# A change to a kernel

A Trainium2 kernel in Tile. Each change is traced through the code before it is run; then its result is given, and at the end why.

## The inputs

From the reference program:

~~~python
D_MODEL = 2048
BATCH = 1
SEQ = 256
DEPTH = 1
MLA_HEADS = 16
Q_LORA_RANK = 512
KV_LORA_RANK = 512
QK_NOPE_DIM = 128
QK_ROPE_DIM = 64
V_HEAD_DIM = 128
ROPE_THETA = 10000.0
Q_BLOCK = 128
SSD_EXPAND = 2
SSD_D_INNER = SSD_EXPAND * D_MODEL
SSD_HEAD_DIM = 64
SSD_HEADS = SSD_D_INNER // SSD_HEAD_DIM
SSD_GROUPS = 8
SSD_STATE = 128
SSD_CONV = 5
SSD_CHUNK = 128
SSD_CONV_DIM = SSD_D_INNER + 2 * SSD_GROUPS * SSD_STATE
FFN_DIM = 5632
FFN_CONV = 3
EPS = 1e-6
IN_WIDTHS = (Q_LORA_RANK, KV_LORA_RANK, QK_ROPE_DIM,
             SSD_D_INNER, SSD_CONV_DIM, SSD_HEADS, SSD_HEADS,
             D_MODEL, D_MODEL)
IN_DIM = sum(IN_WIDTHS)
IN_SPLITS = [int(v) for v in np.cumsum(IN_WIDTHS)[:-1]]
kernel_name = "bidir_hybrid_mla_ssd_convffn"
~~~

The reference program's inputs, by name, type and shape:

~~~text
x: float32 [1, 256, 2048]
positions: int32 [1, 256]
norm_mix_w: float32 [1, 2048]
w_in: float32 [1, 2048, 15552]
q_norm_w: float32 [1, 512]
w_uq: float32 [1, 512, 3072]
kv_norm_w: float32 [1, 512]
w_ukv: float32 [1, 512, 4096]
w_o_attn: float32 [1, 2048, 2048]
ssd_conv_w: float32 [1, 5, 6144]
ssd_conv_b: float32 [1, 6144]
a_log_fwd: float32 [1, 64]
a_log_bwd: float32 [1, 64]
dt_bias_fwd: float32 [1, 64]
dt_bias_bwd: float32 [1, 64]
ssd_d: float32 [1, 64]
ssd_norm_w: float32 [1, 4096]
w_o_ssd: float32 [1, 4096, 2048]
w_out: float32 [1, 2048, 2048]
norm_ffn_w: float32 [1, 2048]
ffn_w_up: float32 [1, 2048, 11264]
ffn_conv_w: float32 [1, 3, 11264]
ffn_conv_b: float32 [1, 11264]
ffn_w_down: float32 [1, 5632, 2048]
norm_final_w: float32 [2048]
~~~

## The kernel

This version passes the check below. Parts that the changes do not touch are left out, as marked.

~~~python
import numpy as np
from contextlib import ExitStack
import concourse.bass as bass
import concourse.tile as tile
from concourse import mybir
from concourse._compat import with_exitstack
F32 = mybir.dt.float32
F32R = mybir.dt.float32r
I32 = mybir.dt.int32
AF = mybir.ActivationFunctionType
ALU = mybir.AluOpType
AX = mybir.AxisListType
P = 128
S = 256
D = 2048
KD = D // P
H_MLA = 16
G = 8
NFF = 44
EPS = 1e-6
QSCALE = (128 + 64) ** -0.5
_VEC = [("nmix", 16), ("qn", 4), ("kvn", 4), ("cw", 240), ("cb", 48), ("dtb", 1), ("alog", 1),
        ("dsk", 32), ("ssdn", 32), ("nffn", 16), ("fcw", 264), ("fcb", 88), ("nfin", 16)]
VOFF, _o = {}, 0
for _n, _k in _VEC:
    VOFF[_n] = _o
    _o += _k
NVEC = _o
C_ID, C_U, C_L, C_INVF, C_SGN = 0, 128, 256, 384, 385
NCONST = 386
TURN = (6.283203125, -1.7821788787841797e-05, 3.968374318722162e-09)
TURN12 = (-0.10137939453125, 2.629893454530935e-05)
TURN22 = (0.21441650390625, 1.3605068146772245e-05)
GS_IN = [(1, 0)] * 6 + [(1, 1), (1, 1)]
class Job:
    def __init__(self, src, nb, mm, evac):
        self.src, self.nb, self.mm, self.evac = src, nb, mm, evac
        self.sides, self.post = [], []
        self.whole = None
# ... lines 40 to 46 stand in the diff
@with_exitstack
def tile_bidir_hybrid_layer(ctx: ExitStack, tc, xT, pos, vec, cst, w_in, w_r, w_v, w_qk, w_oa,
                            w_os, w_out, w_up, w_dn, out, RAWB=3, HB=5, NPG=29, NP1=18):
    nc = tc.nc
    cp = ctx.enter_context(tc.tile_pool(name="cp", bufs=1))
    wp = ctx.enter_context(tc.tile_pool(name="wp", bufs=1))
    pp = ctx.enter_context(tc.tile_pool(name="pp", bufs=1))
    gps = ctx.enter_context(tc.tile_pool(name="gps", bufs=4, space=bass.MemoryType.PSUM))
    sps = ctx.enter_context(tc.tile_pool(name="sps", bufs=4, space=bass.MemoryType.PSUM))
    dr = ctx.enter_context(tc.tile_pool(name="dr", bufs=1, space=bass.MemoryType.DRAM))
    act, dve, pe = nc.scalar, nc.vector, nc.tensor
    def page(shape, dt=F32, name="pg"):
        return pp.tile(shape, dt, tag="pg", bufs=NPG, name=name)
    def p1(shape=(P, S), dt=F32, name="p1"):
        return pp.tile(list(shape), dt, tag="p1", bufs=NP1, name=name)
    def gpsum(shape):
        return gps.tile(shape, F32, tag="g", name="g")
    def spsum(shape):
        return sps.tile(shape, F32, tag="s", name="s")
    def f32(ap):
        return ap.bitcast(F32)
    V = cp.tile([P, NVEC], F32, name="V")
    CT = cp.tile([P, NCONST], F32, name="CT")
    nc.scalar.dma_start(V[:, :16], vec[:, :16])
    xpg = []
    def load_x(q):
        t = page([P, 4, S], name=f"x{q}")
        nc.sync.dma_start(t, xT[:, 4 * q:4 * q + 4, :])
        xpg.append(t)
# ... lines 76 to 79 left out
    def vcol(name, i=0):
        o = VOFF[name] + i
        return V[:, o:o + 1]
    ident, U, L = (CT[:, o:o + P] for o in (C_ID, C_U, C_L))
    jobs = []
    raws = {}
    halves = []
    def load(i):
        if i >= len(jobs) or i in raws:
            return
        j = jobs[i]
        t = wp.tile([P, 16, P], F32, tag="raw", bufs=RAWB, name="raw")
        raws[i] = t
        if i == 0:
            for h in range(2):
                load_x(2 * h)
                nc.sync.dma_start(t[:, 8 * h:8 * h + 8, :], j.src[:, 8 * h:8 * h + 8, :])
                load_x(2 * h + 1)
# ... lines 98 to 103 stand in the diff
            tq = t.rearrange("p (m k) c -> p m k c", m=4)
            for m, src in enumerate(j.src):
                nc.sync.dma_start(tq[:, m], src)
        else:
            nc.sync.dma_start(t[:, :j.nb, :], j.src)
    hl = {}
    hptr = [0]
    def hilo(wh, wl, v):
        act.activation(wh, v, AF.Copy)
        dve.tensor_sub(wl, v, f32(wh))
    sums = {}
    def split_seven(i, h, wh, wl):
        r = raws[i].rearrange("p (m k) c -> p m k c", m=8)
        B11, B12, B21, B22 = r[:, :4, 0, :], r[:, 4:, 0, :], r[:, :4, 1, :], r[:, 4:, 1, :]
        if h == 0:
            vh, vl = (w.rearrange("p (k m) c -> p m k c", k=2) for w in (wh, wl))
            hilo(vh, vl, r[:, :4])
            t = sums[i] = page([P, 2, 4, P], name="T13")
            dve.tensor_add(t[:, 0], B11, B12)
            dve.tensor_add(t[:, 1], B22, B12)
        elif h == 1:
            t = sums.pop(i)
            vh, vl = (w.rearrange("p (k m) c -> p k m c", k=2) for w in (wh, wl))
            hilo(vh, vl, t)
            dve.tensor_add(B12, t[:, 0], B22)
            dve.tensor_add(B21, B12, B21)
        elif h == 2:
            hilo(wh[:, :4, :], wl[:, :4, :], B22)
# ... lines 132 to 144 stand in the diff
            if jobs[i].wide:
                r = raws[i].rearrange("p (m k) c -> p m k c", m=8)[:, 4 * h:4 * h + 4]
                vh, vl = (w.rearrange("p (k m) c -> p m k c", k=2) for w in (wh, wl))
            elif jobs[i].quad:
                r = raws[i].rearrange("p (m k) c -> p m k c", m=4)[:, :, 2 * h:2 * h + 2, :]
                vh, vl = (w.rearrange("p (k m) c -> p m k c", k=2) for w in (wh, wl))
            else:
                r = raws[i][:, 8 * h:8 * h + nb, :]
                vh, vl = wh[:, :nb, :], wl[:, :nb, :]
            act.activation(vh, r, AF.Copy)
            dve.tensor_sub(vl, r, f32(vh))
            hl[hptr[0]] = (wh, wl)
            hptr[0] += 1
    def mm3(ps, wH, wL, xH, xL, first, last):
        pe.matmul(ps, lhsT=wH, rhs=xH, start=first, stop=False)
        pe.matmul(ps, lhsT=wH, rhs=xL, start=False, stop=False)
        pe.matmul(ps, lhsT=wL, rhs=xH, start=False, stop=last)
    def dense(src, nb, get, evac, cell=None, k0=0, ktot=None, merge=True, pool=gpsum):
        cell = {} if cell is None else cell
        ktot = nb if ktot is None else ktot
        def mm(h, n, wh, wl, ks=None):
            if k0 == 0 and h == 0 and "ps" not in cell:
                cell["ps"] = pool([P, 2, S] if merge else [P, S])
            ps = cell["ps"]
            for b in range(n) if ks is None else ks:
                k = k0 + 8 * h + b
                x = get(k)
                if merge:
                    pe.matmul(ps, lhsT=wh[:, b, :], rhs=x, start=k == 0, stop=False)
                else:
                    mm3(ps, wh[:, b, :], wl[:, b, :], x[:, 0, :], x[:, 1, :], k == 0, k == ktot - 1)
        def low(h, n, wl):
            for b in range(n):
                k = k0 + 8 * h + b
                pe.matmul(cell["ps"][:, 0, :], lhsT=wl[:, b, :], rhs=get(k)[:, 0, :], start=False,
                          stop=k == ktot - 1)
        def ev():
            if k0 + nb == ktot:
                evac(cell["ps"])
        j = Job(src, nb, mm, ev)
        if merge:
            j.low = low
        jobs.append(j)
        return j
    def quad(src, q, kt, get, evac):
        cell = {}
        def unit(u):
            def mm(h, n, wh, wl):
                if u == 0 and h == 0:
                    cell["ps"] = [gpsum([P, 512]), gpsum([P, 512])]
                wH, wL = (w.rearrange("p (k m) c -> p k (m c)", k=2) for w in (wh, wl))
                for kk in range(2):
                    k = 4 * u + 2 * h + kk
                    x = get(k)
                    for t in range(2):
                        ts = slice(t * P, (t + 1) * P)
                        ps = cell["ps"][t]
                        pe.matmul(ps, lhsT=x[:, 0, ts], rhs=wH[:, kk, :], start=k == 0, stop=False)
                        pe.matmul(ps, lhsT=x[:, 0, ts], rhs=wL[:, kk, :], start=False, stop=False)
                        pe.matmul(ps, lhsT=x[:, 1, ts], rhs=wH[:, kk, :], start=False, stop=k == kt - 1)
            def ev():
                if 4 * u + 4 == kt:
                    for t in range(2):
                        evac(q, t, cell["ps"][t])
            j = Job([src(4 * q + m)[:, 4 * u:4 * u + 4, :] for m in range(4)], 16, mm, ev)
# ... lines 210 to 212 left out
    def halves_sum(ps, o):
        act.activation(o, ps[:, 1, :], AF.Copy)
# ... lines 215 to 221 left out
    def token_sums(accs):
        ss = [spsum([P, 1]), spsum([P, 1])]
        for i, a in enumerate(accs):
# ... lines 225 to 240 left out
        ps = spsum([P, S])
# ... lines 242 to 245 left out
        ps = spread(diag(rsqrt_tok(token_sums(accs), n)))
# ... lines 247 to 261 left out
    def emit_xsq():
        acc = page([P, 4, S], name="xacc")
        act.activation(acc, xpg[0], AF.Square)
        for q in range(1, 4):
            sq = page([P, 4, S], name="xsq")
# ... lines 267 to 275 left out
        ps = spread(r_x.pop("d"))
# ... lines 277 to 281 left out
    def pair(st, k):
        return st[k // 2][:, :, k % 2, :]
# ... lines 284 to 322 left out
        act.activation(nsinT, a, AF.Sin, scale=-1.0)
        yield act.activation(cosT, a, AF.Sin, scale=0.5)
# ... lines 325 to 328 left out
        for nm in "cs":
# ... lines 330 to 344 left out
    def lat_evac(which, m):
        def ev(ps):
            if m == 0:
                lat[which] = page([P, 4, S], name=which)
                lat[which + "s"] = p1(name=which + "s")
            sq = lat[which + "s"] if m == 0 else p1(name="sq1")
            o = lat[which][:, m, :]
            if len(ps.shape) == 2:
                act.activation(o, ps, AF.Copy)
            else:
                halves_sum(ps, o)
            act.activation(sq, o, AF.Square)
            if m:
                dve.tensor_add(lat[which + "s"], lat[which + "s"], sq)
# ... lines 359 to 370 left out
    def lat_norm2(which, wname):
        ps = spread(lat.pop(which + "d"))
# ... lines 373 to 377 left out
        hi, lo = page([P, 4, S], F32R, name="latH"), page([P, 4, S], F32R, name="latL")
# ... lines 379 to 393 left out
    def dt_softplus():
        v = dts["v"]
        tc.keep_in_program_order(act.activation(nea, vcol("alog"), AF.Exp))
        e, t, t2, o = p1(name="e"), p1(name="t"), p1(name="t2"), p1(name="o")
        tc.keep_in_program_order(act.activation(e, v, AF.Abs))
        act.activation(e, e, AF.Exp, scale=-1.0)
# ... lines 400 to 415 left out
        ps = spsum([P, 2, S])
        for i, nm in enumerate(("dt", "a")):
            for c in range(2):
                pe.transpose(ps[:, i, c * P:(c + 1) * P], dts[nm][:, c * P:(c + 1) * P], ident)
        at = p1((P, 2, P), name="atok")
# ... lines 421 to 424 left out
        at = dts["at"]
        ps = spsum([P, 2, P])
# ... lines 427 to 442 left out
        ps = spsum([P, 2, P])
# ... lines 444 to 465 left out
    def r_job(i):
        hi, lo = lat["qHL"]
        cell = {}
        def mm(h, n, wh, wl):
            ps = gpsum([P, 2, S])
            cell[h] = ps
            for b in range(2):
                for k in range(4):
                    mm3(ps[:, b, :], wh[:, 4 * b + k, :], wl[:, 4 * b + k, :], hi[:, k, :], lo[:, k, :],
                        k == 0, k == 3)
            t = page([P, 2, S], name="rf")
            act.activation(t, ps, AF.Copy)
            cell["f", h] = (t, swapped(t, 2))
        def ev():
            pass
        def ro():
            for h in range(2):
# ... lines 483 to 485 left out
                for j in range(2):
                    s0, s1 = slice(64 * j, 64 * j + 64), slice(64 - 64 * j, 128 - 64 * j)
# ... lines 488 to 493 left out
    def v_job(i):
        hi, lo = lat["kvHL"]
        cell = {}
        def mm(h, n, wh, wl):
            if h == 0:
                cell["ps"] = [gpsum([P, 512]), gpsum([P, 512])]
            wH = wh.rearrange("p (k b) m -> p k (b m)", k=2)
            wL = wl.rearrange("p (k b) m -> p k (b m)", k=2)
            for t in range(2):
                ts = slice(t * P, (t + 1) * P)
                for kk in range(2):
                    k = 2 * h + kk
                    ps = cell["ps"][t]
                    pe.matmul(ps, lhsT=hi[:, k, ts], rhs=wH[:, kk, :], start=k == 0, stop=False)
                    pe.matmul(ps, lhsT=hi[:, k, ts], rhs=wL[:, kk, :], start=False, stop=False)
                    pe.matmul(ps, lhsT=lo[:, k, ts], rhs=wH[:, kk, :], start=False, stop=k == 3)
        def ev():
            vh, vl = page([P, 2, 512], F32R, name="vh"), page([P, 2, 512], F32R, name="vl")
            for t in range(2):
                act.activation(vh[:, t, :], cell["ps"][t], AF.Copy)
                dve.tensor_sub(vl[:, t, :], cell["ps"][t], f32(vh[:, t, :]))
            vv[i] = (vh, vl)
# ... lines 516 to 518 left out
    def qk_job(i):
        def mm(h, n, wh, wl):
            hi, lo = lat["qHL" if h == 0 else "kvHL"]
            ps = gpsum([P, 2, S])
            for b in range(2):
                for k in range(4):
                    mm3(ps[:, b, :], wh[:, 4 * b + k, :], wl[:, 4 * b + k, :], hi[:, k, :], lo[:, k, :],
                        k == 0, k == 3)
            t = page([P, 2, 2, S], F32R, name="qk")
            act.activation(t[:, 0], ps, AF.Copy)
            dve.tensor_sub(t[:, 1], ps, f32(t[:, 0]))
            qk[i, h] = t
# ... lines 531 to 539 left out
        ps = spsum([P, 2, S])
# ... lines 541 to 558 left out
        ps = spsum([P, 2, S])
# ... lines 560 to 570 left out
        ps = spsum([P, S])
# ... lines 572 to 590 left out
    def gate_evac(store):
        def ev(q, t, ps):
            if t == 0:
                store[q] = page([P, 2, 512], name="gate")
            act.activation(store[q][:, t, :], ps, AF.Tanh, scale=0.5)
# ... lines 596 to 610 left out
        act.activation(o, u, AF.Identity, scale=vcol("cw", 2 * 48 + cb), bias=vcol("cb", cb))
# ... lines 612 to 615 left out
    def bc_evac(g, which):
        def ev(ps):
            o = p1(name="bcf")
            conv5(ps, (32 if which == "B" else 40) + g, o)
            hi, lo = p1(dt=F32R, name="bcH"), p1(dt=F32R, name="bcL")
            act.activation(hi, o, AF.Copy)
            dve.tensor_sub(lo, o, f32(hi))
            setattr(grp[g], which, (hi, lo))
        return ev
    def x_evac(g, j):
        def ev(ps):
            if j == 0:
                grp[g].x = page([P, 4, S], name="xs")
            conv5(ps, 4 * g + j, grp[g].x[:, j, :])
        return ev
    def z_evac(g, j):
        def ev(ps):
            if j == 0:
                grp[g].z = page([P, 4, S], name="sz")
            z = grp[g].z[:, j, :]
            halves_sum(ps, z)
            act.activation(z, z, AF.Silu)
# ... lines 638 to 651 left out
        for hh in range(2):
# ... lines 653 to 662 left out
        ps = spsum([P, 2, S])
# ... lines 664 to 698 left out
        px, ps = {}, {}
# ... lines 700 to 726 left out
    def ssd_fin(g, j0):
# ... lines 728 to 732 left out
        else:
            sq = page([P, 2, S], name="sq")
            act.activation(sq, y, AF.Square)
            dve.tensor_add(ssd_ss["a"], ssd_ss["a"], sq)
# ... lines 737 to 740 left out
    def ssd_split(g):
        y = ypg[g]
        for k in range(4):
            act.activation(y[:, k, :], y[:, k, :], AF.Identity, scale=vcol("ssdn", 4 * g + k))
        for b in range(2):
            t = page([P, 2, 2, S], F32R, name="yHL")
            hilo(t[:, 0], t[:, 1], y[:, 2 * b:2 * b + 2, :])
            yHL[2 * g + b] = t
    def sums_of(w, e, o):
        t0, t1 = slice(0, P), slice(P, S)
        W1, R, N4, N2 = w
        dve.tensor_sub(W1, e[..., t1], o[..., t1])
        dve.tensor_sub(R, e[..., t1], e[..., t0])
        dve.tensor_sub(N2, e[..., t0], W1)
        dve.tensor_sub(N4, o[..., t0], N2)
    yS = {}
    def ssd_sums(g):
# ... lines 758 to 760 left out
        hi, lo = page([P, 4, 2, P], F32R, name="ySh"), page([P, 4, 2, P], F32R, name="ySl")
        hilo(hi, lo, w)
        for b in range(2):
            yS[2 * g + b] = hi[:, :, b, :], lo[:, :, b, :]
    SEVEN = ((("M1", "A11"), ("M2", "A12")), (("M5", "W1"), ("M7", "R")), (("M3", "N4"), ("M6", "N2")),
             (("M4", "A22"),))
    def seven_left(pr, st, nm):
        if nm in ("A11", "A12", "A22"):
            k, t = int(nm[2]) - 1, int(nm[1]) - 1
            return [pr[:, i, k, t * P:(t + 1) * P] for i in range(2)]
        i = ("W1", "R", "N4", "N2").index(nm)
        return [a[:, i, :] for a in st]
    def mixed_run(n, order, src, st, sm, cap):
        M, left, res = {}, {}, {}
        for kp, sv in order:
            for nm, c in ([(nm, 1) for hh in SEVEN for nm, _ in hh] if sv
                          else [(nm, 2) for nm in ("M2", "M3", "M4", "P22")]):
                left[nm] = left.get(nm, 0) + 3 * c
        total = dict(left)
        sevens_left = [sum(sv for _, sv in order)]
        def add(nm, aH, aL, bH, bL):
            if nm not in M:
                M[nm] = spsum([P, 512]) if nm in ("M1", "M5", "M6", "M7") else gpsum([P, 512])
            for x, w in ((aH, bH), (aH, bL), (aL, bH)):
                pe.matmul(M[nm], lhsT=x, rhs=w, start=left[nm] == total[nm], stop=left[nm] == 1)
                left[nm] -= 1
        def inner():
            c, v = page([P, 2, 512], name="m15"), page([P, 2, 512], name="vx")
            m1, m5, V, X = c[:, 0, :], c[:, 1, :], v[:, 0, :], v[:, 1, :]
            act.activation(m1, M["M1"], AF.Copy)
            act.activation(m5, M["M5"], AF.Copy)
            dve.tensor_sub(V, M["M6"], m1)
            dve.tensor_add(X, M["M7"], V)
            dve.tensor_add(V, V, m5)
            dve.tensor_add(m5, X, m5)
            res.update({(0, 0): m1, (1, 0): X, (0, 1): V, (1, 1): m5})
        def outer(h):
            for t, nm in ((0, ("M2", "M3")[h]), (1, ("M4", "P22")[h])):
                o = res[t, h]
                dve.tensor_tensor(o, M[nm], o, ALU.subtract if nm == "M4" else ALU.add)
            cap(n, h, res)
        def unit(i, kp, sv):
            def mm(h, nb, wh, wl):
                if sv:
                    for a, (nm, lf) in enumerate(SEVEN[h]):
                        aH, aL = seven_left(st[kp], sm[kp], lf)
                        add(nm, aH, aL, *(w[:, 4 * a:4 * a + 4, :].rearrange("p m c -> p (m c)")
                                          for w in (wh, wl)))
                else:
                    wH, wL = (w.rearrange("p (k m) c -> p k (m c)", k=2) for w in (wh, wl))
                    for k in range(2):
                        for t, nm in ((0, ("M2", "M3")[h]), (1, ("M4", "P22")[h])):
                            aH, aL = (st[kp][:, j, k, t * P:(t + 1) * P] for j in range(2))
                            add(nm, aH, aL, wH[:, k, :], wL[:, k, :])
                    if i == len(order) - 1:
                        outer(h)
            def ev():
                if sv:
                    sevens_left[0] -= 1
# ... lines 820 to 826 stand in the diff
        assert not order[-1][1] and not order[0][1]
        return [unit(i, kp, sv) for i, (kp, sv) in enumerate(order)]
    mixS, mixT, mHL = {}, {}, {}
    def mix_load(q):
        mixS[q] = page([P, 2, 512], name="mixS")
        nc.sync.dma_start(mixS[q], mixD[q])
    def mix_in(q, res):
        g = mixT[q] = mixS[q]
        for t in range(2):
            o = res[t, q % 2]
            dve.scalar_tensor_tensor(o, ts_[q][:, t, :], 1.0, o, ALU.add, ALU.mult)
            dve.scalar_tensor_tensor(g[:, t, :], o, r_ssd["t"][:, t:t + 1], g[:, t, :], ALU.mult, ALU.add)
    def mix_channels(q, pool=spsum):
        for i in range(2):
            ps = pool([P, 2, S])
            for b in range(2):
                for t in range(2):
                    m = 2 * i + b
                    pe.transpose(ps[:, b, t * P:(t + 1) * P], mixT[q][:, t, m * P:(m + 1) * P], ident)
            v = mHL[2 * q + i] = page([P, 2, 2, S], F32R, name="mHL")
            act.activation(v[:, 0], ps, AF.Copy)
            dve.tensor_sub(v[:, 1], ps, f32(v[:, 0]))
    hp, hHL = {}, {}
    ssh = p1(name="ssh")
    def x_load(q):
        hp[q] = page([P, 4, S], name="h")
        nc.sync.dma_start(hp[q], xT[:, 4 * q:4 * q + 4, :])
    def sumsq(acc, v, first):
        if first:
            act.activation(acc, v, AF.Square)
        else:
            sq = p1(name="sqh")
            act.activation(sq, v, AF.Square)
            dve.tensor_add(acc, acc, sq)
    def wo_evac(m):
        def ev(ps):
            h = hp[m // 4][:, m % 4, :]
            for b in range(2):
                dve.scalar_tensor_tensor(h, ps[:, b, :], 0.5, h, ALU.mult, ALU.add)
            if m % 2 == 0:
                hHL[m // 2] = page([P, 2, 2, S], F32R, name="hHL")
            hi, lo = hHL[m // 2][:, 0, m % 2, :], hHL[m // 2][:, 1, m % 2, :]
            w = vcol("nffn", m)
            act.activation(hi, h, AF.Identity, scale=w)
            dve.scalar_tensor_tensor(lo, h, w, f32(hi), ALU.mult, ALU.subtract)
            sumsq(ssh, h, m == 0)
        return ev
# ... lines 874 to 876 left out
    gv, aHL = {}, {}
    def conv3(ps, cb):
        u, o = p1(name="u"), p1(name="uc")
        sum_times(ps, r_ffn["r"], u)
        act.activation(o, u, AF.Identity, scale=vcol("fcw", 88 + cb), bias=vcol("fcb", cb))
        for k, a, b in ((0, slice(1, S), slice(0, S - 1)), (2, slice(0, S - 1), slice(1, S))):
            dve.scalar_tensor_tensor(o[:, a], u[:, b], vcol("fcw", k * 88 + cb), o[:, a], ALU.mult, ALU.add)
        return o
    def gate_ev(m):
        def ev(ps):
            o = conv3(ps, m)
            act.activation(o, o, AF.Silu)
            gv[m] = o
        return ev
    def val_ev(m):
        def ev(ps):
            o = conv3(ps, NFF + m)
            dve.tensor_mul(o, o, gv.pop(m))
            if m % 2 == 0:
                aHL[m // 2] = page([P, 2, 2, S], F32R, name="aHL")
            hi, lo = aHL[m // 2][:, 0, m % 2, :], aHL[m // 2][:, 1, m % 2, :]
            act.activation(hi, o, AF.Copy)
            dve.tensor_sub(lo, o, f32(hi))
            if m % 2 == 0:
                even[0] = o
# ... lines 902 to 990 stand in the diff
        for q in range(4):
            for k in range(0, 4, 2):
                h = hp[q][:, k:k + 2, :]
                dve.tensor_tensor(h, rb.broadcast_to([P, 2, S]), h, ALU.mult)
                if k or q in (0, 3):
                    a = k if q in (0, 3) else 0
                    eng = nc.sync if (q + k // 2) % 2 else nc.scalar
                    eng.dma_start(out[:, 4 * q + a:4 * q + k + 2, :], hp[q][:, a:k + 2, :])
    win_i = [0]
    GS_AT = [10 + 16]
    gs_blocks = []
    for g in range(G):
        for f, n in ((0, 6), (1, 4)):
            GS_AT[0] += n
            gs_blocks += [GS_AT[0] + i for i in range(GS_IN[g][f])]
            GS_AT[0] += GS_IN[g][f]
    gs_blocks += [GS_AT[0] + i for i in range(16 - len(gs_blocks))]
    gate_blocks = set(range(10, 26)) | set(gs_blocks)
    def win(evac, st=nHL, merge=True):
        while win_i[0] in gate_blocks:
            win_i[0] += 1
        j = dense(w_in[win_i[0]], 16, lambda k: pair(st, k), evac, merge=merge)
# ... lines 1013 to 1015 left out
    def at(slot, fn, *a):
        late.append((slot, lambda: fn(*a)))
# ... lines 1018 to 1046 left out
    ga_units = [u for q in range(4) for u in quad(lambda m: w_in[10 + m], q, 16, lambda k: pair(nHL, k),
                                                  gate_evac(ta))]
    gs_units = [u for q in range(4) for u in quad(lambda m: w_in[gs_blocks[m]], q, 16, lambda k: pair(nHL, k),
                                                  gate_evac(ts_))]
    def ga_job():
        jobs.append(ga_units[ga[0]])
        ga[0] += 1
    def defer(maker, src, i):
        cell = {}
        def mm(*a):
            if "j" not in cell:
                n = len(jobs)
                r = maker(i)
                cell["j"] = r
                del jobs[n:]
            j = cell["j"][0] if isinstance(cell["j"], tuple) else cell["j"]
            j.mm(*a)
        def ev():
            j = cell["j"][0] if isinstance(cell["j"], tuple) else cell["j"]
            j.evac()
        jobs.append(Job(src[i], 16, mm, ev))
        return cell
    def R(i):
        s = len(jobs)
# ... lines 1071 to 1074 left out
    def QK(i):
        s = len(jobs)
# ... lines 1077 to 1081 left out
    for it in "g R0 g g g V0 QK0 g QK1 g V1 QK2 g QK3 V2 R1 g QK4 g QK5 g V3 QK6 g QK7 g g g g g".split():
        if it == "g":
            ga_job()
        elif it[0] == "R":
            R(int(it[1]))
        elif it[0] == "V":
# ... lines 1088 to 1090 left out
    order = [(int(w.lstrip("S")), w[0] == "S") for w in "0 S4 1 S5 2 S6 3 7".split()]
    for n in range(2):
        jobs += mixed_run(n, order, lambda m, k: w_oa[m:m + 8, :, k:k + 2, :].rearrange("m p k c -> p m (k c)"),
                          oT, oS, oa_cap)
    gs = [0]
    def gate_s(n):
        for _ in range(n):
            jobs.append(gs_units[gs[0]])
            gs[0] += 1
    for g in range(G):
        b = len(jobs)
# ... lines 1102 to 1109 left out
        e, f = len(jobs) - b, 1
# ... lines 1111 to 1122 left out
    b = len(jobs)
# ... lines 1124 to 1126 left out
    runs = [[(int(w.lstrip("S")), w[0] == "S") for w in r.split()] for r in runs]
# ... lines 1128 to 1134 left out
    for n in range(2):
        assert sorted(kp for kp, _ in runs[n]) == list(range(16))
        jobs += mixed_run(n, runs[n], lambda m, k: w_os[m:m + 8, k // 16, :, k % 16:k % 16 + 2, :].rearrange(
            "m p k c -> p m (k c)"), yHL, yS, cap)
    at(b + 17, ssd_r)
    for q in range(2):
        at(b + 17 + q, mix_load, q)
        at(b + 18 + q, lambda q: mix_in(q, done[0]), q)
        at(b + 19 + q, mix_channels, q)
        at(b + 25 + q, mix_load, 2 + q)
    b = len(jobs)
    cells = [{} for _ in range(4)]
    for h in range(2):
        for m in range(4):
            dense(w_out[m][:, 8 * h:8 * h + 8, :], 8, lambda k: pair(mHL, k), wo_evac(m), cells[m], 8 * h, 16,
                  pool=spsum)
    for q in range(2):
        at(b + 2 + 2 * q, mix_channels, 2 + q, gpsum)
    for m in range(4, 16):
        dense(w_out[m], 16, lambda k: pair(mHL, k), wo_evac(m))
# ... lines 1155 to 1189 stand in the diff
    assert all(i in gate_blocks for i in range(win_i[0], w_in.shape[0])) and gs[0] == ga[0] == 16
    for s, fn in late:
        jobs[s].sides.append(fn)
    base = []
    def first_slab():
        ps = gpsum([P, S])
        for k in range(16):
            pe.matmul(ps, lhsT=raws[0][:, k, :], rhs=xw[k // 4][:, k % 4, :], start=k == 0, stop=k == 15)
        return ps
    jobs[0].whole = first_slab
    for i, j in enumerate(jobs):
        base.append(len(halves))
        if j.whole:
            continue
        for h in range(j.nh):
            halves.append((i, h, min(8, j.nb - 8 * h) if j.nb > 8 * h else 8))
# ... lines 1206 to 1208 left out
    nc.sync.dma_start(V[:, 16:], vec[:, 16:])
    warm = spsum([P, P])
# ... lines 1211 to 1227 left out
    def high(i, late=0):
        j, lows, left = jobs[i], [], []
        for h in range(j.nh):
            n = base[i] + h
            ahead(i, first if j.low else n)
            wh, wl = hl.pop(n)
            nb = halves[n][2]
            last = 8 * h + nb == j.nb
            if late and last:
                j.mm(h, nb, wh, wl, range(nb - late))
                left.append(lambda: j.mm(h, nb, wh, wl, range(nb - late, nb)))
            else:
                j.mm(h, nb, wh, wl)
            if j.low:
                lows.append((h, n, wl))
        return (lows, left[0]) if late else lows
    def rest(i, lows):
        j = jobs[i]
# ... lines 1246 to 1248 left out
        raws.pop(i, None)
        for fn in j.post:
            fn()
        j.evac()
    def sides(i):
        load(i + RAWB - 1)
        for fn in jobs[i].sides:
            fn()
    i = 0
    while i < len(jobs):
        j = jobs[i]
        first = base[i]
        sides(i)
        if j.whole:
            ps = j.whole()
            raws.pop(i, None)
            lat_evac("q", 0)(ps)
            i += 1
        elif j.mate:
# ... lines 1268 to 1286 left out
def _layout(inp):
# ... lines 1288 to 1310 left out
    seq = [r(0, 1024), r(o[2], o[3]), r(o[2], o[3]), r(o[5], o[7])]
# ... lines 1312 to 1337 left out
def kernel(**inputs):
# ... lines 1339 to 1343 left out
    for name in _NAMES:
        a = np.ascontiguousarray(lay[name])
        arrays[f"in_{name}"] = a
        args.append(nc.dram_tensor(f"in_{name}", a.shape, mybir.dt.from_np(a.dtype), kind="ExternalInput").ap())
    args.append(nc.dram_tensor("out_0", (P, KD, S), F32, kind="ExternalOutput").ap())
# ... lines 1349 to 1352 left out
~~~

## The check

Each version is built for the chip and then run in the instruction-level simulator with its race detector on. The run must end, and the outputs must be finite and agree with the reference within bounds. A version can fail by a data race, a semaphore race, a deadlock, NaN or inf, wrong values, a read of memory that it has not written, or a refusal by the build. The simulator fills memory that was never written with NaN and refuses most reads of bytes that still belong to an earlier tile. Tile gives a tile its slot at its first write; tiles of one tag take their slots in the order in which the code first writes them, while other ready work may be reordered; a deadlock over slots is found when the kernel is built. The race detector takes semaphore waits and drains, with what follows from them, as order. Queue order serves between TensorE's matmuls and transposes, except in the row-tile case below; on another engine it does not order a compute instruction's write after an earlier compute instruction's read, whatever the distance. It also counts as data races, when nothing orders them, two engines on one PSUM bank and 32-partition quadrant, reads included; two matmuls from different row tiles of one tiling mode into one bank and quadrant; and two Pool instructions in which different Q7 cores both read or both write the same 16 partitions, the cores being counted from each operand's start partition. A wait on an engine's compute instruction covers its earlier compute instructions. Most reads of SBUF or PSUM bytes last written under another tensor's name are refused, padding included.

## Change 1, to the kernel above

~~~diff
--- before.py
+++ after.py
@@ -40,7 +40,7 @@
         self.quad = False
         self.low = None
         self.mate = False
-        self.seven = False
+        self.seven = 0
         self.wide = False
         self.late = 0
         self.nh = (nb + 7) // 8
@@ -98,6 +98,9 @@
         elif i == 1:
             for h in range(2):
                 nc.sync.dma_start(t[:, 8 * h:8 * h + 8, :], j.src[:, 8 * h:8 * h + 8, :])
+        elif j.seven == 2:
+            nc.sync.dma_start(t[:, :8, :], j.src[0])
+            nc.sync.dma_start(t[:, 8:12, :], j.src[1])
         elif j.wide:
             nc.sync.dma_start(t.rearrange("p (m k) c -> p m (k c)", m=8), j.src)
         elif j.quad:
@@ -132,13 +135,35 @@
             hilo(wh[:, 4:, :], wl[:, 4:, :], B12)
         else:
             hilo(wh[:, :4, :], wl[:, :4, :], B21)
+    def split_one(i, h, wh, wl):
+        r = raws[i].rearrange("p (m k) c -> p m k c", m=8)
+        B11, B12, B22 = r[:, :4, 0, :], r[:, 4:, 0, :], r[:, 4:, 1, :]
+        if h == 0:
+            t, t2 = page([P, 2, 4, P], name="T13"), page([P, 4, P], name="T2")
+            sums[i], T2[jobs[i].kp] = t, t2
+            dve.tensor_add(t[:, 0], B11, B12)
+            dve.tensor_add(t[:, 1], B22, B12)
+            hilo(wh[:, :4, :], wl[:, :4, :], B11)
+            hilo(wh[:, 4:, :], wl[:, 4:, :], t[:, 0])
+            dve.tensor_add(t2, t[:, 0], B22)
+        else:
+            hilo(wh[:, :4, :], wl[:, :4, :], sums.pop(i)[:, 1])
+            hilo(wh[:, 4:, :], wl[:, 4:, :], T2[jobs[i].kp])
+    def split_two(i, h, wh, wl):
+        r = raws[i]
+        if h == 0:
+            dve.tensor_add(r[:, 8:12, :], r[:, 8:12, :], r[:, 0:4, :])
+            hilo(wh, wl, r[:, 0:8, :])
+        else:
+            hilo(wh[:, :4, :], wl[:, :4, :], r[:, 8:12, :])
+    T2 = {}
     def split_to(n):
         while hptr[0] < min(n, len(halves)):
             i, h, nb = halves[hptr[0]]
             wh = wp.tile([P, 8, P], F32R, tag="wh", bufs=HB, name="wh")
             wl = wp.tile([P, 8, P], F32R, tag="wl", bufs=HB, name="wl")
             if jobs[i].seven:
-                split_seven(i, h, wh, wl)
+                (split_seven, split_one, split_two)[int(jobs[i].seven) % 7](i, h, wh, wl)
                 hl[hptr[0]] = (wh, wl)
                 hptr[0] += 1
                 continue
@@ -820,7 +845,7 @@
                     if sevens_left[0] == 0:
                         inner()
             j = Job(src(8 * n, 2 * kp), 16, mm, ev)
-            j.wide, j.seven = True, sv
+            j.wide, j.seven = True, 7 * sv
             if sv:
                 j.nh = 4
             return j
@@ -902,89 +927,145 @@
             elif m // 2 in sevens:
                 act_sums(aS, m // 2, even[0], o)
         return ev
-    even, aS, tok = {}, {}, {}
-    NU = 5
-    sevens = {8 * p + u for p in range(2) for u in range(NU)}
+    even, aS = {}, {}
+    NS, NK = 18, 22
+    sevens = set(range(NS))
     def act_sums(st, kp, e, o):
         w = page([P, 4, P], name="asum")
         sums_of([w[:, i, :] for i in range(4)], e, o)
         t = page([P, 2, 4, P], F32R, name="aS")
         hilo(t[:, 0], t[:, 1], w)
         st[kp] = t[:, 0], t[:, 1]
-    def seven_jobs(p):
-        cell = {}
-        def job(u):
-            kp = 8 * p + u
-            def mm(h, n, wh, wl):
-                for i, (nm, a) in enumerate(SEVEN[h]):
-                    if u == 0:
-                        cell[nm] = spsum([P, 512]) if h < 2 else gpsum([P, 512])
-                    aH, aL = seven_left(aHL[kp], aS[kp], a)
-                    bH, bL = (w[:, 4 * i:4 * i + 4, :].rearrange("p m c -> p (m c)") for w in (wh, wl))
-                    pe.matmul(cell[nm], lhsT=aH, rhs=bH, start=u == 0, stop=False)
-                    pe.matmul(cell[nm], lhsT=aH, rhs=bL, start=False, stop=False)
-                    pe.matmul(cell[nm], lhsT=aL, rhs=bH, start=False, stop=u == NU - 1)
-            def ev():
-                if u == NU - 1:
-                    seven_evac(p, cell)
-            c0 = 2 * kp * P
-            j = Job(w_dn[0:8, :, c0:c0 + 2 * P].rearrange("m p c -> p m c"), 16, mm, ev)
-            j.seven, j.wide, j.nh = True, True, 4
-            return j
-        return [job(u) for u in range(NU)]
-    def seven_evac(p, M):
+    aD = dr.tile([NK, P, 2, 2, S], F32, name="aD")
+    n4D = dr.tile([NK, P, 2, P], F32, name="n4D")
+    t2D = dr.tile([NK, P, 4, P], F32, name="t2D")
+    n4, M, tok, left = {}, {}, {}, {}
+    for nm in ("M1", "M5", "M7", "M6", "M2", "M3", "M4", "P22"):
+        left[nm] = (3 * NS if nm != "P22" else 0) + (6 * (NK - NS) if nm in ("M2", "M3", "M4", "P22") else 0)
+    total = dict(left)
+    def add(nm, aH, aL, bH, bL):
+        if nm not in M:
+            M[nm] = spsum([P, 512])
+        for x, w in ((aH, bH), (aH, bL), (aL, bH)):
+            pe.matmul(M[nm], lhsT=x, rhs=w, start=left[nm] == total[nm], stop=left[nm] == 1)
+            left[nm] -= 1
+    def half(w, a):
+        return w[:, 4 * a:4 * a + 4, :].rearrange("p m c -> p (m c)")
+    def dn_src(kp):
+        return w_dn[0:8, :, 2 * kp * P:2 * kp * P + 2 * P].rearrange("m p c -> p m c")
+    def unit_one(kp, spill):
+        def mm(h, n, wh, wl):
+            for a, (nm, lf) in enumerate(((("M1", "A11"), ("M5", "W1")), (("M7", "R"), ("M6", "N2")))[h]):
+                add(nm, *seven_left(aHL[kp], aS[kp], lf), half(wh, a), half(wl, a))
+            if h == 1:
+                nc.sync.dma_start(t2D[kp], T2.pop(kp))
+                for i in range(2):
+                    nc.sync.dma_start(n4D[kp, :, i, :], f32(aS[kp][i][:, 2, :]))
+                if spill:
+                    nc.sync.dma_start(aD[kp], f32(aHL[kp]))
+        def ev():
+            if kp == NS - 1:
+                inner()
+        j = Job(dn_src(kp), 16, mm, ev)
+        j.wide, j.seven, j.kp = True, 1, kp
+        jobs.append(j)
+    def second(kp):
+        def mm(h, n, wh, wl):
+            o = [aHL[kp][:, i, 1, :] for i in range(2)]
+            if h == 0:
+                add("M2", o[0][:, :P], o[1][:, :P], half(wh, 0), half(wl, 0))
+                add("M3", n4[kp // 4][:, kp % 4, 0, :], n4[kp // 4][:, kp % 4, 1, :], half(wh, 1), half(wl, 1))
+            else:
+                add("M4", o[0][:, P:], o[1][:, P:], half(wh, 0), half(wl, 0))
+        k1 = 2 * kp + 1
+        j = Job((w_dn[0:8, :, k1 * P:k1 * P + P].rearrange("m p c -> p m c"), t2D[kp]), 16, mm, last_unit)
+        j.seven = 2
+        jobs.append(j)
+    def plain(kp):
+        def mm(h, n, wh, wl):
+            wH, wL = (w.rearrange("p (k m) c -> p k (m c)", k=2) for w in (wh, wl))
+            for k in range(2):
+                for t, nm in ((0, ("M2", "M3")[h]), (1, ("M4", "P22")[h])):
+                    aH, aL = (aHL[kp][:, j, k, t * P:(t + 1) * P] for j in range(2))
+                    add(nm, aH, aL, wH[:, k, :], wL[:, k, :])
+        j = Job(dn_src(kp), 16, mm, last_unit)
+        j.wide = True
+        jobs.append(j)
+    def inner():
         c, v = page([P, 2, 512], name="m15"), page([P, 2, 512], name="vx")
         m1, m5, V, X = c[:, 0, :], c[:, 1, :], v[:, 0, :], v[:, 1, :]
-        act.activation(m1, M["M1"], AF.Copy)
-        act.activation(m5, M["M5"], AF.Copy)
-        if p == 0:
-            for t in range(2):
-                tok[t] = page([P, 2, 512], name="tok")
-        def total(o, a, b, op):
-            if p == 0:
-                dve.tensor_tensor(o, a, b, op)
-            else:
-                dve.tensor_add(o, o, a)
-                dve.tensor_tensor(o, o, b, op)
-        dve.tensor_sub(V, M["M6"], m1)
-        dve.tensor_add(X, M["M7"], V)
+        act.activation(m1, M.pop("M1"), AF.Copy)
+        act.activation(m5, M.pop("M5"), AF.Copy)
+        dve.tensor_sub(V, M.pop("M6"), m1)
+        dve.tensor_add(X, M.pop("M7"), V)
         dve.tensor_add(V, V, m5)
-        total(tok[0][:, 1, :], M["M3"], V, ALU.add)
-        total(tok[1][:, 0, :], M["M4"], X, ALU.subtract)
-        total(tok[0][:, 0, :], M["M2"], m1, ALU.add)
-        if p == 0:
-            dve.tensor_add(tok[1][:, 1, :], X, m5)
-        else:
-            total(tok[1][:, 1, :], X, m5, ALU.add)
+        dve.tensor_add(m5, X, m5)
+        tok.update({(0, 0): m1, (1, 0): X, (0, 1): V, (1, 1): m5})
+    def last_unit():
+        if any(left.values()):
+            return
+        for nm, o in (("M2", tok[0, 0]), ("M4", tok[1, 0]), ("M3", tok[0, 1]), ("P22", tok[1, 1])):
+            dve.tensor_tensor(o, M.pop(nm), o, ALU.subtract if nm == "M4" else ALU.add)
+    def n4_load(g, n):
+        n4[g] = page([P, 4, 2, P], F32R, name="n4")
+        nc.sync.dma_start(f32(n4[g][:, :n]), n4D[4 * g:4 * g + n].rearrange("k p h c -> p k h c"))
+    def a_load(kp):
+        aHL[kp] = page([P, 2, 2, S], F32R, name="aHL")
+        nc.sync.dma_start(f32(aHL[kp]), aD[kp])
     def seven_channels(i):
         ps = spsum([P, 2, S])
         for b in range(2):
             m = 2 * i + b
             for t in range(2):
-                pe.transpose(ps[:, b, t * P:(t + 1) * P], tok[t][:, m // 4, (m % 4) * P:(m % 4 + 1) * P], ident)
+                pe.transpose(ps[:, b, t * P:(t + 1) * P], tok[t, m // 4][:, (m % 4) * P:(m % 4 + 1) * P], ident)
         h = hp[i // 2][:, 2 * (i % 2):2 * (i % 2) + 2, :]
         dve.tensor_add(h, h, ps)
+        for b in range(2):
+            fin_block(2 * i + b, h[:, b, :])
     ssf = p1(name="ssf")
     fin = {}
     fin_t = cp.tile([P, 1], F32, name="fin_t")
+    def fin_block(m, h):
+        if m < 15:
+            sumsq(ssf, h, not fin)
+            fin["n"] = 1
+        else:
+            fin["sq"] = p1(name="sqf")
+            act.activation(fin["sq"], h, AF.Square)
+        if m == 8:
+            act.activation(fin_t, ssf[:, :1], AF.Sqrt)
+        act.activation(h, h, AF.Identity, scale=vcol("nfin", m))
     def dn_evac(m, last):
         def ev(ps):
             h = hp[m // 4][:, m % 4, :]
-            if last and m == 15:
-                dve.tensor_add(h, h, ps)
-            else:
-                for b in range(2):
-                    dve.tensor_add(h, h, ps[:, b, :])
+            for b in range(2):
+                dve.tensor_add(h, h, ps[:, b, :])
             if last:
-                if m < 15:
-                    sumsq(ssf, h, m == 0)
-                else:
-                    fin["sq"] = p1(name="sqf")
-                    act.activation(fin["sq"], h, AF.Square)
-                if m == 2:
-                    act.activation(fin_t, ssf[:, :1], AF.Sqrt)
-                act.activation(h, h, AF.Identity, scale=vcol("nfin", m))
+                fin_block(m, h)
         return ev
+    def down(m, k0, k1, last):
+        cell, n = {}, (k1 - k0 + 15) // 16
+        w = (k1 - k0) // n
+        for i in range(n):
+            o = (k0 + i * w) * P
+            dense(w_dn[m][:, o:o + w * P].rearrange("p (k m) -> p k m", m=P), w, lambda k: pair(aHL, k0 + k),
+                  dn_evac(m, last), cell, i * w, k1 - k0)
+    def down_last(m, k1):
+        w, cell = k1 // 2, {}
+        def h():
+            return hp[m // 4][:, m % 4, :]
+        def mm(hh, n, wh, wl):
+            ps = cell["ps"][:, 0, :]
+            for b in range(n):
+                k = w + 8 * hh + b
+                x = pair(aHL, k)
+                mm3(ps, wh[:, b, :], wl[:, b, :], x[:, 0, :], x[:, 1, :], False, k == k1 - 1)
+        def ev():
+            dve.tensor_add(h(), h(), cell["ps"][:, 0, :])
+            fin_block(m, h())
+        j = dense(w_dn[m][:, :w * P].rearrange("p (k m) -> p k m", m=P), w, lambda k: pair(aHL, k), None, cell, 0, k1)
+        j.post.append(lambda: dve.tensor_add(h(), h(), cell["ps"][:, 1, :]))
+        jobs.append(Job(w_dn[m][:, w * P:k1 * P].rearrange("p (k m) -> p k m", m=P), w, mm, ev))
     def final():
         r = spread(diag(rsqrt_tok(token_sums([ssf, fin["sq"]]), D)))
         rb = r.unsqueeze(1)
@@ -1155,35 +1236,40 @@
     for q in range(4):
         at(b + max(4 * q, 0), x_load, q)
     b = len(jobs)
-    parts = ((0, 16), (16, 32), (32, 44))
     turns = [b]
-    def down(pi, m, k0, k1):
-        return dense(w_dn[m][:, k0 * P:k1 * P].rearrange("p (k m) -> p k m", m=P), k1 - k0,
-                     lambda k: pair(aHL, k0 + k), dn_evac(m, pi == 2), merge=not (pi == 2 and m == 15))
-    for pi, (m0, m1) in enumerate(parts):
-        for m in range(m0, m1):
-            dense(w_up[2 * m], 16, lambda k: pair(hHL, k), gate_ev(m)).mate = True
-            dense(w_up[2 * m + 1], 16, lambda k: pair(hHL, k), val_ev(m))
-        turns.append(len(jobs))
-        if pi == 2:
-            for m in range(16):
-                down(pi, m, m0, m1).mate = m % 2 == 0 and m < 14
-            continue
-        units = seven_jobs(pi)
-        km = m0 + 2 * NU
-        down(pi, 8, m0, m1).mate = True
-        down(pi, 9, m0, m1)
-        for m in range(10, 15):
-            if units:
-                jobs.append(units.pop(0))
-            down(pi, m, m0, m1)
-        assert not units
-        down(pi, 15, m0, m1).mate = True
-        for m in range(8):
-            down(pi, m, km, m1).mate = m % 2 == 1 and m < 7
-        if pi:
-            for i in range(4):
-                at(len(jobs) - 4 + i, seven_channels, i)
+    K0 = 14
+    for m in range(NFF):
+        dense(w_up[2 * m], 16, lambda k: pair(hHL, k), gate_ev(m)).mate = True
+        dense(w_up[2 * m + 1], 16, lambda k: pair(hHL, k), val_ev(m))
+        kp = m // 2 - 1
+        if m % 2 == 0 and 0 <= kp < NS:
+            unit_one(kp, kp < K0)
+        elif kp >= NS:
+            second(K0 + kp - NS)
+    e = len(jobs)
+    for g, i in ((3, -16), (4, -9), (0, 7), (1, 13), (2, 18)):
+        at(e + i, n4_load, g, 4 if g < 4 else NS - 16)
+    plain(18)
+    second(17)
+    seq = "d8 d9 p19 p20 d10 d11 p21 s0 d12 d13 s1 s2 s3 d14 d15 s4 s5 e8 s6 s7 e9 s8 s9 e10 s10 s11 e11 s12 s13 e12 e13 e14 e15"
+    lo = {}
+    for w in seq.split():
+        i, n = len(jobs), int(w[1:])
+        lo[w] = i
+        if w[0] == "d":
+            down(n, 2 * K0, 2 * NK, False)
+            jobs[i].mate = n % 2 == 0
+        elif w[0] == "e" and n < 15:
+            down(n, 0, 2 * K0, True)
+            jobs[i].mate = True
+        elif w[0] == "e":
+            down_last(n, 2 * K0)
+        else:
+            (plain if w[0] == "p" else second)(n)
+    for kp in range(K0):
+        at(lo["p19"] + kp if kp < 11 else lo["s4"] + kp - 11, a_load, kp)
+    for i in range(4):
+        at(lo["e12"] + 1 + i, seven_channels, i)
     jobs[b].post.append(ffn_r)
     for i in turns:
         jobs[i].late = 1
~~~

### Trace

1. Hunks in the diff's order.
- Job: `seven` becomes an integer.
- `load`: a new branch for `seven == 2` fills raw blocks 0:8 from `w_dn` and 8:12 from DRAM.
- New `split_one` and `split_two`, pages `T13` and `T2`, and a dispatch by `int(seven) % 7`.
- `mixed_run`: `7 * sv`.
- The down projection is rewritten: DRAM tiles `aD`, `n4D`, `t2D`; counters `left` and `total`; PSUM tiles `M` of pool `sps` (4 bufs); jobs `unit_one`, `second`, `plain`; `inner`, `last_unit`, loads, `fin_block`, `down`, `down_last`.
- The schedule: a loop over m, then `seq`, then the `at` slots.

2. Does the dispatch pick the right split? `7 * True` is 7, 7 % 7 is 0, so `split_seven`; 1 gives `split_one`; 2 gives `split_two`; `7 * False` is 0, which `if jobs[i].seven:` skips. In `load`, 7 and 1 are not 2, so both fall to `j.wide`. This is consistent.

3. Do the weight combinations keep the algebra? In the printed `split_seven`, M1 takes B11, M2 takes B21, M5 takes B11+B12, M7 takes B22+B12, M6 takes T2 = B11+B12+B22, M3 takes B22, M4 takes T2+B21. `split_one` puts B11 and `t[:, 0]` in half 0, then `t[:, 1]` and T2 in half 1; `unit_one` pairs M1, M5, then M7, M6. `split_two` has B21 in blocks 0:4 (m 0 to 3, odd k), B22 in 4:8, and adds B21 to T2 in 8:12; `second` pairs M2, M3, then M4. The left operands A12 and A22 are `o[..][:, :P]` and `o[..][:, P:]` of k = 1, as `seven_left` gives. The algebra agrees.

4. Are the DRAM round trips written before they are read? `unit_one` at h == 1 issues `nc.sync.dma_start(t2D[kp], T2.pop(kp))` and the two `n4D` stores; `T2[kp]` was set in `split_one` at h == 0. `second(14)` comes at m = 38, its raw load two slots earlier, while `unit_one(14)` runs at m = 30. The Trainium skill's DMA page says that two DMAs on one queue are not ordered for data, so queue order is not the argument. The DRAM tiles come from `dr.tile` under Tile, which tracks read-after-write and emits the wait on the first DMA. Shapes match: `[P, 4, P]` and `[P, 2, P]`.

5. Do PSUM slots of `sps` run out? M1, M5, M7, M6 occupy four slots from `unit_one(0)` to `unit_one(17)`; `inner()` pops them at kp == 17 (m = 36). M2, M3, M4 then open at the first `second` (m = 38) and P22 at `plain(18)`. That is four again. `seven_channels` needs a slot only from `lo["e12"] + 1`. The dense jobs of the FFN use `gpsum`. No excess is visible here.

6. Does the count of terms meet `left`? For M2, M3 and M4 it is 3 × 18 + 6 × 4 = 78; for P22 it is 24. So exactly 18 calls of `second` and 4 of `plain` are required. The plains are 18, 19, 20, 21: four. The seconds after the loop are 17 and s0 to s13: fifteen. The loop must therefore give three: 14, 15, 16. Its lines are
`if m % 2 == 0 and 0 <= kp < NS:`
`elif kp >= NS:`
with `kp = m // 2 - 1`. First trips: m = 0 and 1 give kp = -1, nothing; m = 2 gives kp 0, `unit_one(0)`; m = 3 gives kp 0, odd, and 0 >= 18 is false, nothing. Middle: m = 36 gives `unit_one(17)`; m = 37 nothing. Last: m = 38 gives kp 18, `second(14)`; m = 39 gives 39 // 2 - 1 = 18, and the `elif` has no parity test, so `second(14)` again; m = 40 and 41 both give `second(15)`; m = 42 and 43 both give `second(16)`.

7. So the loop creates six seconds rather than three. Does anything remove the repeat? `second` appends a job unconditionally, `n4` and `aHL` are read and not popped, and `t2D[kp]` can be read again. Nothing raises on the repeat. The `at` slots do not break: e - 16 is now the first `second(14)` itself (m = 38 occupies e - 18 to e - 16), and `sides` runs ahead of its matmuls, so `n4[3]` is loaded in time. `n4[4]` loads at e - 9, ahead of the `second(16)` at e - 4.

8. Follow the counters. Six seconds, then `second(17)`, make 7; s0 to s10 bring 18. The four plains are all done before s0. After s10, M2 is 78 - 24 - 54 = 0, likewise M3 and M4, and P22 is 0, so `if any(left.values()):` is false and `last_unit` combines and pops M2, M4, M3 and P22 then. At that moment the sums hold kp 14, 15 and 16 twice and lack kp 11, 12 and 13 altogether.

9. What do s11, s12 and s13 do? `nm not in M` opens new `spsum` tiles; `start=left[nm] == total[nm]` is 0 == 78, false, so each new tile begins with an accumulating matmul. The Trainium skill's PSUM page says that such a matmul adds where the written bit is set. The four slots were just used by M2, M3, M4 and P22, so it adds to an earlier tile's bytes. `left` goes to -3, -6, -9, which is truthy, so `last_unit` returns; these tiles are never evacuated. Whether the simulator counts that accumulation as a refused read is not shown by a printed line.

10. Does the wrong total reach the output? `seven_channels` transposes `tok[t, m // 4]` into `hp` blocks 0 to 7, then `fin_block`, then `out`. Three of 22 channel pairs are missing from M2, M3 and M4 terms, so the Strassen-like cancellation also breaks: M1, M5, M6 and M7 still include kp 11 to 13 once. The error is of the size of the terms themselves, finite, and shifts the final norm for all blocks.

11. Remaining places. Pages around s0: `hp` 4, `tok` 2, `aHL` 14 to 21 8, at most 11 early reloads and 3 `n4` pages, 28 of 29; omitted lines limit this count. `down` with 28 blocks gives n = 2, w = 14, and its get uses k0 + k, consistent. `down_last` reads `ps[:, 1, :]` after the first half in `post`, then continues only `ps[:, 0, :]` with stop at k = 27; Tile orders the bank. `fin_block(8)` is the first call, so `ssf` is written before the `Sqrt`.

12. Weighing. The repeated seconds are certain on every schedule and nothing in the build counts them. The result is expected to be finite and wrong. The competing form is a refusal at s11's accumulation onto a reused bank, which would be met earlier if the simulator checks accumulating writes. The forecast is wrong values.

Verdict before the run: it gives wrong values (chance of passing: 4 in 100).

### Result

The version read memory that it had not written, or went out of bounds.

~~~text
RuntimeError: Attempt to read data for psum tensor s_18541 (id: 421) accessed memory that's potentially conflicting with
  - s_17525 (line 65, id: 409)
~~~

## Trying a fix

Steps 6 and 9 found it: `elif kp >= NS:` lacks the parity test. `s_18541` is likely the `M2` that s11 opens with `start` false; it accumulates over `s_17525`, likely the finished `P22`. The repair must supply three loop seconds, so `total` never runs out early.

~~~diff
--- before.py
+++ after.py
@@ -1245,5 +1245,5 @@
         if m % 2 == 0 and 0 <= kp < NS:
             unit_one(kp, kp < K0)
-        elif kp >= NS:
+        elif m % 2 == 0 and kp >= NS:
             second(K0 + kp - NS)
     e = len(jobs)
~~~

The loop now gives seconds 14, 15 and 16 once; with 17 and s0 to s13 that is 18, so `left` reaches zero exactly at s13. `second(14)` moves to e - 13, after the `n4[3]` load at e - 16, and `n4[4]` at e - 9 still precedes `second(16)` at e - 3. The earlier page peak stays near 28 of 29. What remains is a second fault in left-out mate or page code that this one hid; a pass is more likely. Chance of passing: 80 in 100.

The patched version stopped with an error in the simulator.

~~~text
RuntimeError: Attempt to read from psum tensor g_18921 but that data is in the middle of an accumulation group. 
~~~

### A second try, on top of the first

The first fault is gone: the refusal on an `s` tile no longer shows, and another that it hid does. `g_18921` is a `gpsum` tile, likely the one of `down_last(15, 28)`. There `dense` gets 14 blocks with `ktot` 28, so its merged matmuls have `stop=False` and its `low` ones reach only k = 13, short of the stop at k = 27. The change's `j.post.append(...)` then reads `ps[:, 1, :]` while the group is open; only the second job's `mm3` stops it, at k = `k1 - 1` = 27. Step 11 passed this because it weighed ordering alone. The read must follow that stop. Every merged job that ends its range of k closes the tile through half 0 and reads both halves afterwards, so the add belongs in `ev`. The other `down` jobs evacuate only once `k0 + nb == ktot`.

~~~diff
--- before.py
+++ after.py
@@ -1062,8 +1062,8 @@
                 mm3(ps, wh[:, b, :], wl[:, b, :], x[:, 0, :], x[:, 1, :], False, k == k1 - 1)
         def ev():
-            dve.tensor_add(h(), h(), cell["ps"][:, 0, :])
+            for b in range(2):
+                dve.tensor_add(h(), h(), cell["ps"][:, b, :])
             fin_block(m, h())
         j = dense(w_dn[m][:, :w * P].rearrange("p (k m) -> p k m", m=P), w, lambda k: pair(aHL, k), None, cell, 0, k1)
-        j.post.append(lambda: dve.tensor_add(h(), h(), cell["ps"][:, 1, :]))
         jobs.append(Job(w_dn[m][:, w * P:k1 * P].rearrange("p (k m) -> p k m", m=P), w, mm, ev))
     def final():
~~~

Both halves are now read after the matmul with `stop` at k = 27, as in the other merged jobs that evacuate, and `fin_block` still follows both adds. No tile, slot or matmul is added; the `g` tile was already held until `ev`. The build has passed, and the simulator likely ran to the last down block, so little code is left to hide a fault. The comparison of values after the new round trips remains; a pass is likely. Chance of passing: 88 in 100.

The patched version passed the check.

The pass confirms both patches together; nothing was run on a chip. The parity test restores the 18 seconds, and reading in `ev` puts the add after the stop: a cure of both faults. The second gives up the early add of half 1 beside the last job. In the first cause, "so `total` never runs out early" should name `left`; `total` stays fixed. The "Every" of the second cause rests partly on left-out lines, and both tile identities are inferred, since the messages name no job.

## Why change 1 failed

Two rules decide the case. The first is the check's: a tile's first matmul must not add onto bytes of an earlier tile, which it does without `start` where the written bit is set, since that add reads them. Before the change `start=u == 0` tied the start to the unit, so no count could run past it; afterwards `left[nm] == total[nm]` is true only at the first matmul counted for each name, which for M2, M3 and M4 lies in the first second.

The second rule is the simulator's, shown by the run: data of a group still open may not be read, even when no later matmul writes those columns. Before the change each down job covered its whole range of k, so `stop` came before `dn_evac`.

A chip would be harmed by the first fault: kp 14 to 16 counted twice and 11 to 13 lost (not run). Its stray sums are never read out. The second would do a chip no harm by the PSUM page of the Trainium skill, which has hardware allow a synchronised read of a partial sum and `last_mm` without effect. Tile orders that read, and half 1 is complete by then.

The trace in hindsight. Steps 6 to 8 found the first cause and its count correctly. Step 12 went wrong in ranking: it forecast the wrong total and left step 9's accumulation as the "competing form", although it said that this form "would be met earlier if the simulator checks accumulating writes".

Step 9 said that no printed line shows whether that counts as a refused read. The check's rule on bytes of an earlier tile made it the likelier outcome: the PSUM page has such a matmul add onto the old value where the bit is set, which is a read. s11 runs before `seven_channels` and before any output is compared, so the refusal had to come first, and step 10's wrong sums were never reached.

Step 11 named the read of `ps[:, 1, :]` and the stop at k = 27 that follows it, but let it pass with "Tile orders the bank". Order was not the question; whether the group was closed was. The text of the check does not print that rule, and the run after the first patch showed it. The patched version has neither fault.

To carry over. When `start` and the final evacuation hang on a countdown of terms, count the jobs queued against it: one job too many can open a fresh PSUM tile with a matmul that lacks `start`, which this checker refuses as a read where it adds onto an earlier tile's bytes, and one too few never reaches the `stop` or the evacuation. Where a group spans two jobs, check also that each read of its tile comes after the matmul with `stop`; order alone does not satisfy the simulator.
